# A change to a kernel

A Trainium2 kernel in raw Bass. Each change is traced through the code before it is run; then its result is given, and at the end why.

## The inputs

From the reference program:

~~~python
D_MODEL = 1024
BATCH = 1
SEQ = 512
DEPTH = 1
DEC_BATCH = 1
DEC_SEQ = 32
PAST_LEN = 256
CHUNK = 64
EPS = 1e-6
MLA_HEADS = 8
Q_LORA = 256
KV_LORA = 128
NOPE_DIM = 64
ROPE_DIM = 32
V_DIM = 64
ROPE_THETA = 10000.0
QBLK = 128
GLA_HEADS = 4
GLA_DK = 128
GLA_DV = 256
GATE_RANK = 16
GATE_TEMP = 16.0
GLA_BLOCK = 16
N_GROUPS = 4
EXPERTS_PER_GROUP = 8
N_EXPERTS = 32
TOP_K = 2
EXPERT_FF = 512
ROUTE_BLOCK = 128
IN_SPLITS = (Q_LORA, KV_LORA, ROPE_DIM, GLA_HEADS * GLA_DK, GLA_HEADS * GLA_DK, GLA_HEADS * GLA_DV, GATE_RANK, GLA_HEADS * GLA_DV, D_MODEL, D_MODEL)
IN_COLS = Q_LORA + KV_LORA + ROPE_DIM + 2 * GLA_HEADS * GLA_DK + 2 * GLA_HEADS * GLA_DV + GATE_RANK + 2 * D_MODEL
kernel_name = "streaming_mla_gla_hier_moe"
~~~

The reference program's inputs, by name, type and shape:

~~~text
x_prompt: float32 [1, 512, 1024]
x_sample: float32 [1, 32, 1024]
cache_ckv: float32 [1, 1, 256, 128]
cache_krope: float32 [1, 1, 256, 32]
state_gla: float32 [1, 1, 4, 128, 256]
w_in: float32 [1, 1024, 5552]
g_norm_mix: float32 [1, 1024]
g_qnorm: float32 [1, 256]
w_uq: float32 [1, 256, 768]
g_kvnorm: float32 [1, 128]
w_ukv: float32 [1, 128, 1024]
w_gate2: float32 [1, 16, 512]
b_gate2: float32 [1, 512]
g_gla_norm: float32 [1, 256]
w_branch_a: float32 [1, 512, 1024]
w_branch_b: float32 [1, 1024, 1024]
w_out: float32 [1, 1024, 1024]
g_norm_ffn: float32 [1, 1024]
w_router_group: float32 [1, 1024, 4]
b_router_group: float32 [1, 4]
w_router_expert: float32 [1, 1024, 32]
b_router_expert: float32 [1, 32]
w_exp_gate: float32 [1, 32, 1024, 512]
w_exp_up: float32 [1, 32, 1024, 512]
w_exp_down: float32 [1, 32, 512, 1024]
g_norm_final: float32 [1024]
~~~

## The kernel

This version passes the check below. Parts that the changes do not touch are left out, as marked.

~~~python
from contextlib import ExitStack
import numpy as np
import concourse.bass as bass
from concourse import mybir
ALU = mybir.AluOpType
ACT = mybir.ActivationFunctionType
AX = mybir.AxisListType
F32 = mybir.dt.float32
F32R = mybir.dt.float32r
BF16 = mybir.dt.bfloat16
U32 = mybir.dt.uint32
I32 = mybir.dt.int32
P = 128
D = 1024
SEQ, DEC, PAST = 512, 32, 256
TOK = SEQ + DEC
HALF = TOK // 2
NT = 5
ROWS = [P, P, P, P, DEC]
KD = D // P
EPS = 1e-6
HEADS, Q_LORA, KV_LORA, NOPE, ROPE, VD = 8, 256, 128, 64, 32, 64
QK = NOPE + ROPE
ATT_SCALE = float(1.0 / np.sqrt(QK))
GH, DK, DV, RANK = 4, 128, 256, 16
SUB = 32
GROUPS, PER_GROUP, NE, FF = 4, 8, 32, 512
SLOTS = 64
NMAIN = NE * SLOTS
NOVER = (2 * TOK) // (SLOTS + 1)
NBLK = NE + NOVER
PAIRS = NE // 2
NSETS = 3
ROUNDS = PAIRS // NSETS
assert ROUNDS * NSETS + 1 == PAIRS
SPARE = (NE - 3) % NSETS
KEYS = SEQ + PAST + DEC
BIG = 1e30
# ... lines 39 to 44 stand in the diff
for _name, _n in (("cq", Q_LORA), ("kv", KV_LORA), ("kr", ROPE), ("gq", GH * DK), ("gk", GH * DK), ("gv", GH * DV),
                  ("lr", RANK), ("gr", GH * DV), ("ga", D), ("gb", D)):
    COLS[_name] = _c
    _c += _n
CONST_AT = {}
_c = 0
for _name, _n in (("ident", P), ("tri16", P), ("causal", P), ("before", P), ("rope", TOK), ("iota4", GROUPS),
                  ("iota32", NE), ("over_base", NE), ("round", NE), ("blocks", NOVER), ("neg_lane", SLOTS), ("iota_blk", NBLK),
                  ("token", NT), ("half", 1)):
    CONST_AT[_name] = (_c, _n)
    _c += _n
NCONST = _c
def shape_constants():
    c = np.zeros((P, NCONST), np.float32)
    def put(name, a):
        at, n = CONST_AT[name]
        c[:, at:at + n] = a
    r = np.arange(P)
    put("ident", np.eye(P))
    put("tri16", (r[:, None] <= r[None, :]) / 16.0)
    put("causal", r[None, :] <= r[:, None])
    put("before", r[:, None] < r[None, :])
    half = ROPE // 2
    inv = np.float32(10000.0) ** (-np.arange(half, dtype=np.float32) / np.float32(half))
# ... lines 69 to 79 left out
    put("neg_lane", -1.0 * np.arange(SLOTS))
    put("iota_blk", ROUND + np.arange(NBLK) * float(SLOTS))
    put("token", r[:, None] + P * np.arange(NT) - float(VACANT))
    put("half", 1.0 * (r[:, None] >= SLOTS))
# ... lines 84 to 112 left out
UNITS = [(hp, i, a) for hp in range(HEADS // 2) for i in range(NT) for a in range(2)]
# ... lines 114 to 136 left out
OUT_INDEX = {(k, j): n for n, (k, j, _) in enumerate(OUT)}
# ... lines 138 to 151 left out
        self.eng, self.sem, self.n = eng, sem, 0
# ... lines 153 to 173 left out
def hT_low(engine, eng, i, hT_hi_ready, hT_hi, hT_lo, hT_f, hT_ready):
    eng.wait_ge(hT_hi_ready, i + 1)
    tok = slice(i * P, i * P + ROWS[i])
# ... lines 177 to 182 left out
def _build(nc, t, ctx):
    def sem(name):
        return ctx.enter_context(nc.semaphore(name))
# ... lines 186 to 199 left out
    R = Region(BASE)
    X = R("x_rows", [P, NT, D])
    cst = R("cst", [P, NCONST])
    mean256 = R("mean256", [P, P])
    mean128 = R("mean128", [P, P])
    ones = R("ones", [P, P])
# ... lines 206 to 225 left out
    G1 = R("gather_at", [P, NBLK])
    S1 = R("scatter_at", [P, NBLK])
# ... lines 228 to 231 left out
    RING = R.at
# ... lines 233 to 249 left out
    V = A("V", [P, 7, HEADS * VD])
# ... lines 251 to 316 left out
    assert MG >= MG0
    E_ = Region(YT)
    yT = E_("yT", [P, 8, TOK])
    mg_hi = E_("mg_hi", [P, 8, TOK], F32R)
    mg_lo = E_("mg_lo", [P, 8, TOK], F32R)
    F_ = Region(MG)
    h2 = F_("h2", [P, NT, D])
    K_ = Region(RING)
    xsb = K_("xsb", [P, D])
    xsT = K_("xsT", [P, KD, P])
    hg = K_("hg", [P, 2, FF])
    hT2 = K_("hT2", [P, 2, 4, SLOTS])
    yo = K_("yo", [P, 2, FF])
    W_ = Region(K_.at)
    parts = [W_(f"we{n}", [P, 4096]) for n in range(3 * NSETS)]
    we = [parts[1:4], parts[4:7], [parts[0], parts[7], parts[8]]]
    PART = 16384
    assert K_.at + PART >= HT and K_.at + 6 * PART <= YT and K_.at + 7 * PART <= MG and W_.at >= F_.at
    RT = W_.at
    M_ = Region(RING + 4096)
# ... lines 337 to 345 stand in the diff
    assert SQ >= AFTER_OB - 8 * TOK * 4 and SQ + 2 * TOK * 4 <= AFTER_OB
    assert M_.at <= K_.at
    zc_at = (W_.at - 9 * PART, W_.at - 9 * PART + PART // 2, W_.at - 2 * PART, W_.at - 3 * PART // 2, W_.at - PART)
    zc = [nc.alloc_sbuf_tensor_at(f"zc{n}", [P, 2, D], F32, offset=at) for n, at in enumerate(zc_at)]
    assert [parts.index(p) for p in we[SPARE]] == [0, 7, 8]
    def gate_home(n, j):
        return sg1 if n else sg0 if j < EARLY_A else sg2
    def con(name, rows=P):
        at, n = CONST_AT[name]
        return cst[0:rows, at:at + n]
    proj = ctx.enter_context(nc.psum_tensor("proj", [P, 2, 2, 512], F32))
    bank = ctx.enter_context(nc.psum_tensor("bank", [P, 4, 512], F32))
    rows = nc.dram_tensor("token_rows", (TOK, D), F32, kind="Internal").ap()
    ys = nc.dram_tensor("expert_out", (4 * TOK, FF), F32, kind="Internal").ap()
    w_in, w_uq, w_ukv = flat("w_in"), flat("w_uq"), flat("w_ukv")
    w_a, w_b, w_o = flat("w_branch_a"), flat("w_branch_b"), flat("w_out")
    w_eg = t["w_exp_gate"].rearrange("a e (p k) f -> (a e) p (k f)", p=P)
    w_eu = t["w_exp_up"].rearrange("a e (p k) f -> (a e) p (k f)", p=P)
    w_ed = t["w_exp_down"].rearrange("a e (p k) f -> (a e) p (k f)", p=P)
    def x_src(i):
# ... lines 366 to 370 left out
    we_loaded = [[sem(f"we_loaded{s}_{n}") for n in range(3)] for s in range(NSETS)]
# ... lines 372 to 421 left out
    la_ready = sem("la_ready")
    cum_done = sem("cum_done")
    bS_ready = sem("bS_ready")
    ex_arg = sem("ex_arg")
    ex_ready = sem("ex_ready")
    kq_ready = sem("kq_ready")
    att_done = sem("att_done")
    att_masked = sem("att_masked")
    attT_done = sem("attT_done")
    attT_copied = sem("attT_copied")
    kdT_done = sem("kdT_done")
    kdT_copied = sem("kdT_copied")
    S_ready = sem("S_ready")
    S_stored = sem("S_stored")
    osq_ready = sem("osq_ready")
    og_gated = sem("og_gated")
    og_ready = sem("og_ready")
    ob_high = sem("ob_high")
    ob_ready = sem("ob_ready")
# ... lines 441 to 446 stand in the diff
    x2_squared = sem("x2_squared")
    x2_copied = sem("x2_copied")
    x2_rms = sem("x2_rms")
    x2_inv = sem("x2_inv")
    h2_ready = sem("h2_ready")
    rt_exp_in = sem("rt_exp_in")
    rt_exp_out = sem("rt_exp_out")
# ... lines 454 to 460 stand in the diff
    gidx_ready = sem("gidx_ready")
    xsb_set = sem("xsb_set")
    dispatched = sem("dispatched")
    all_stored = sem("all_stored")
    more_idx = sem("more_idx")
    meta_ready = sem("meta_ready")
    xs_loaded = sem("xs_loaded")
    xsT_done = sem("xsT_done")
    xsT_copied = sem("xsT_copied")
    more_x = sem("more_x")
    more_w = sem("more_w")
    more_xT = sem("more_xT")
    more_xT_copied = sem("more_xT_copied")
    more_up = sem("more_up")
    more_silu = sem("more_silu")
    more_act = sem("more_act")
    more_hT = sem("more_hT")
    more_hT_copied = sem("more_hT_copied")
    more_down = sem("more_down")
# ... lines 480 to 533 left out
    numbers = con("rope")
# ... lines 535 to 541 left out
    def _(sp):
        def weight_source(n):
            kind, j = WT[n]
            dst = raw[n % NRAW]
            if kind == "kr":
                d3 = dst[:, :].rearrange("p (k c) -> p k c", k=KD)
                src = w_in.rearrange("(k p) c -> p k c", p=P)
                lr, k0 = COLS["lr"], COLS["kr"]
                return [(d3[:, :, 0:64], src[:, :, lr:lr + 64]), (d3[:, :, 64:96], src[:, :, k0:k0 + 32]),
                        (d3[:, :, 96:112], src[:, :, k0 + 16:k0 + 32]), (d3[:, :, 112:128], src[:, :, k0:k0 + 16])]
            if kind == "uq":
                d4 = dst[:, :].rearrange("p (k h c) -> p k h c", k=2, h=4)
                src = w_uq.rearrange("(k p) (h c) -> p k h c", p=P, c=QK)
                return [p for k in range(2) for p in (
                    (d4[:, k, :, 0:96], src[:, k, 4 * j:4 * j + 4, :]),
                    (d4[:, k, :, 96:112], src[:, k, 4 * j:4 * j + 4, 80:96]),
                    (d4[:, k, :, 112:128], src[:, k, 4 * j:4 * j + 4, 64:80]))]
# ... lines 559 to 563 left out
        def load_weights(n):
            if n >= NRAW:
                sp.wait_ge(w_split, n - NRAW + 1)
            for dst, src in weight_source(n):
                sp.dma_start(dst, src).then_inc(w_loaded[n % NRAW], 16)
        for i in range(NT):
            sp.dma_start(X[0:ROWS[i], i, :], x_src(i)).then_inc(rows_loaded[i], 16)
            if i == 0:
                sp.dma_start(cst[:, :], t["shape_constants"]).then_inc(const_loaded, 16)
# ... lines 573 to 587 left out
        sp.dma_start(b_rt[:, 0:GROUPS], t["b_router_group"].to_broadcast([P, GROUPS])).then_inc(sides_loaded, 16)
        sp.dma_start(b_rt[:, GROUPS:], t["b_router_expert"].to_broadcast([P, NE])).then_inc(sides_loaded, 16)
        sp.dma_start(w_rt[:, :, 0:GROUPS], flat("w_router_group").rearrange("(k p) c -> p k c", p=P)).then_inc(sides_loaded, 16)
        sp.dma_start(w_rt[:, :, GROUPS:GROUPS + NE], flat("w_router_expert").rearrange("(k p) c -> p k c", p=P)).then_inc(sides_loaded, 16)
        for n in range(NRAW, len(WT)):
            load_weights(n)
            if n == WT_INDEX["gr", EARLY_GR]:
# ... lines 595 to 599 left out
                zeros = S_smp[:, 0:2, :].rearrange("p a b -> p (a b)").unsqueeze(1).to_broadcast([P, 4 * TOK // P, FF])
# ... lines 601 to 609 left out
                sp.dma_start(t["gla_sample"].rearrange("a b h p v -> p (a b h) v"), S_smp[:, :, :]).then_inc(S_stored, 16)
            if 0 <= n - WT_INDEX["ga", 6] < NT:
                i = n - WT_INDEX["ga", 6]
                sp.wait_ge(ob_ready, GH)
                sp.wait_ge(mg_ready, 1)
                sp.dma_start(X[0:ROWS[i], i, :], x_src(i)).then_inc(rows_loaded[i], 16)
        def load_expert(s, part, e, cols=slice(0, 4096), done=None):
            w = (w_eg, w_eu, w_ed)[part]
            src = w[e:e + 1] if isinstance(e, int) else w[bass.ds(e, 1)]
            sp.dma_start(we[s][part][:, cols], src.rearrange("o p n -> (o p) n")[:, cols]).then_inc(done or we_loaded[s][part], 16)
        sp.wait_ge(proj_done, OUT_INDEX["wb", 7] + 1)
        sp.wait_ge(mg_ready, 8)
        for s, part in ((0, 0), (0, 1), (0, 2), (1, 0), (1, 1)):
            load_expert(s, part, s)
        sp.dma_start(g_fin[:, :], t["g_norm_final"].rearrange("(a d) -> a d", a=1).to_broadcast([P, D])).then_inc(late_loaded, 16)
        sp.dma_start(numbers, t["token_numbers"].to_broadcast([P, TOK])).then_inc(late_loaded, 16)
        sp.wait_ge(proj_done, OUT_INDEX["wo", 7] + 1)
        load_expert(2, 0, 2)
        for i in range(NT):
            sp.wait_ge(h2_ready, i + 1)
# ... lines 630 to 636 stand in the diff
            sp.wait_ge(up_done, it * (2 * NSETS) + u + 2)
            for part in range(2):
                load_expert((u + 1) % NSETS, part, it * (2 * NSETS) + u + 1 + NSETS)
            sp.wait_ge(down_done, it * (2 * NSETS) + u + 1)
            load_expert(u % NSETS, 2, it * (2 * NSETS) + u + NSETS)
        full, rest = divmod(NE - NSETS - 3, 2 * NSETS)
        sp.wait_ge(up_done, 1)
        for part in range(2):
            load_expert(0, part, NSETS)
        with sp.Fori(0, full) as it:
            for u in range(2 * NSETS):
                next_weights(it, u)
        for u in range(rest):
            next_weights(full, u)
        sp.wait_ge(down_done, NE - 5)
        load_expert((NE - 3) % NSETS, 2, NE - 3)
        sp.wait_ge(up_done, NE - 4)
        for part in range(2):
            load_expert((NE - 2) % NSETS, part, NE - 2)
        sp.wait_ge(up_done, NE - 3)
        for part in range(2):
            load_expert((NE - 1) % NSETS, part, NE - 1, slice(0, 2048))
        for part in range(2):
            load_expert((NE - 1) % NSETS, part, NE - 1, slice(2048, 4096), half_loaded[part])
# ... lines 661 to 663 left out
        load_expert((NE - 1) % NSETS, 2, NE - 1, slice(0, 2048))
        load_expert((NE - 1) % NSETS, 2, NE - 1, slice(2048, 4096), half_loaded[2])
# ... lines 666 to 689 left out
    def _(pool):
# ... lines 691 to 701 left out
        def low_output(h):
            two = slice(2 * h, 2 * h + 2)
# ... lines 704 to 706 left out
        def gate_output(h):
            two = slice(2 * h, 2 * h + 2)
# ... lines 709 to 729 left out
        pool.sem_inc(more_free, 1)
        pool.wait_ge(rows_stored, 16 * NT)
        pool.wait_ge(gidx_ready, 1)
        gather(xsb, P, xs_loaded)
        pool.wait_ge(ys_zeroed, 16)
        pool.wait_ge(gidx_ready, 2)
        pool.sem_inc(dispatched, 1)
        gather(xsb, P, xs_loaded)
        def put(it, u):
            pool.wait_ge(yo_ready, it * (2 * NSETS) + u + 1)
            pool.sem_inc(dispatched, 1)
            scatter(u % 2, ys_stored[u % 2])
        def pair(it, m):
# ... lines 743 to 745 left out
            if not last_pair(it, m):
                pool.wait_ge(gidx_ready, it * NSETS + m + 3)
                pool.sem_inc(dispatched, 1)
                gather(xsb, P, xs_loaded)
# ... lines 750 to 753 left out
        with pool.If(n_more > 0):
# ... lines 755 to 757 left out
            with pool.Fori(0, NOVER) as b:
                with pool.If(b < n_more):
                    pool.wait_ge(more_idx, b + 1)
                    pool.sem_inc(dispatched, 1)
                    gather(xsb2, SLOTS, more_x)
                    pool.wait_ge(more_yo, b + 1)
                    pool.sem_inc(dispatched, 1)
                    scatter(0, more_stored)
                    pool.wait_ge(more_stored, b * 16 + 16)
                    pool.sem_inc(more_free, 1)
        for s in range(2):
            pool.wait_ge(ys_stored[s], 16 * (PAIRS - 1))
        pool.sem_inc(all_stored, 1)
    @block.tensor
    def _(pe):
        ident = con("ident")
# ... lines 774 to 781 left out
        def add_x(slot, j):
            for i in range(NT):
                r = ROWS[i]
                for half in range(2):
                    a, b = max(i * P, half * HALF), min(i * P + r, (half + 1) * HALF)
                    if a < b:
                        pe.matmul(proj[:, slot, half, a - half * HALF:b - half * HALF], X[0:r, i, j * P:(j + 1) * P],
                                  ident[0:r, a - i * P:b - i * P], start=False, stop=False)
# ... lines 790 to 792 left out
        def product_part(kind, j, taken, part, parts):
# ... lines 794 to 801 left out
            for m, (k, w, r) in list(enumerate(terms))[part * size:(part + 1) * size]:
# ... lines 803 to 807 left out
                for half in range(2):
                    mm = pe.matmul(proj[:, slot, half, 0:HALF], w[:, at:at + P], r[:, k, half * HALF:(half + 1) * HALF],
# ... lines 810 to 815 left out
        for i in range(NT):
# ... lines 817 to 820 left out
            for k in range(KD):
                at = (k % 4) * P
                mm = pe.transpose(bank[:, 2 * (i % 2) + k // 4, at:at + r], xn[i % 2][0:r, k * P:(k + 1) * P], ident[0:r, 0:r])
# ... lines 824 to 834 left out
        for half in range(2):
            for j in range(2):
                mm = pe.matmul(bank[:, half, 0:HALF], mean256[:, :], cqs[:, j, half * HALF:(half + 1) * HALF],
# ... lines 838 to 840 left out
        for half in range(2):
            mm = pe.matmul(bank[:, 2 + half, 0:HALF], mean128[:, :], kvs[:, half * HALF:(half + 1) * HALF],
# ... lines 843 to 847 left out
        for b in range(4):
            mm = pe.transpose(bank[:, 0, b * P:(b + 1) * P], caches[:, b // 2, b % 2, :], ident)
# ... lines 850 to 852 left out
        for i in range(4):
            pe.transpose(bank[:, 1, i * P:(i + 1) * P], ckvA[:, i * P:(i + 1) * P], ident)
        pe.transpose(bank[0:DEC, 2, 0:P], ckvA[:, SEQ + PAST:KEYS], ident)
        pe.wait_ge(kpe_ready, 1)
        for i in range(4):
            pe.transpose(bank[:, 2, P + i * ROPE:P + (i + 1) * ROPE], kpeA[64:96, i * P:(i + 1) * P], ident[64:96, 64:96])
        pe.transpose(bank[0:DEC, 2, 256:256 + ROPE], kpeA[64:96, SEQ + PAST:KEYS], ident[64:96, 64:96]).then_inc(out_T, 1)
# ... lines 860 to 870 left out
        def keys(hp):
            o, slot = take("K", hp)
            for half in range(2):
                mm = pe.matmul(proj[:, slot, half, 0:KEYS // 2], w_kv[:, hp * P:(hp + 1) * P],
                               ckvA[:, half * (KEYS // 2):(half + 1) * (KEYS // 2)], start=True, stop=True)
# ... lines 876 to 896 left out
        def turn_probs(u):
# ... lines 898 to 902 left out
            for b, kr_, _ in key_blocks(i):
                mm = pe.transpose(bank[0:kr_, 2, b * r:(b + 1) * r], prob[u % 3][0:r, b * P:b * P + kr_], ident[0:r, 0:r])
# ... lines 905 to 939 left out
        for c in range(NT):
            L = ROWS[c]
# ... lines 942 to 948 left out
        def decays(c):
            L = ROWS[c]
# ... lines 951 to 954 left out
            for h in range(GH):
                mm = pe.matmul(bank[:, cum_bank(c), h * P:h * P + L], la[0:L, c, h * DK:(h + 1) * DK], con("tri16")[0:L, 0:L],
                               start=True, stop=True)
            mm.then_inc(cum_done, 1)
        def turn_values(j):
# ... lines 960 to 965 left out
            for i in range(4):
                pe.transpose(bank[:, j % 2, i * P:(i + 1) * P], gvT[j % 2][:, i * P:(i + 1) * P], ident)
            pe.transpose(bank[0:DEC, 2 + j % 2, 0:P], gvT[j % 2][:, SEQ:TOK], ident).then_inc(gvT_done, 1)
# ... lines 969 to 977 left out
        for c in range(NT):
            L = ROWS[c]
            exK, exQ2, exKd, exQ1, _ = chunk_views(L, c)
# ... lines 981 to 991 left out
            for h in range(GH):
                mm = pe.transpose(bank[0:L, 3, h * P:(h + 1) * P], exKd[:, h, :], ident)
# ... lines 994 to 997 left out
            for h in range(GH):
                mm = pe.transpose(bank[0:L, 2, h * P:h * P + L], att[0:L, h, 0:L], ident[0:L, 0:L])
# ... lines 1000 to 1024 left out
        def o_mean(h):
            o, slot = take("om", h)
            pe.wait_ge(osq_ready, h + 1)
            for half in range(2):
                for j in range(2):
                    mm = pe.matmul(proj[:, slot, half, 0:HALF], mean256[:, :], osq[h % 2][:, j, half * HALF:(half + 1) * HALF],
# ... lines 1031 to 1035 left out
        o_mean(1)
        product("wa", 4)
        o_mean(2)
        o_mean(3)
        product("ga", 5)
        product("wa", 5)
        for j in range(EARLY_A):
            product("gb", j)
            product("wb", j)
        for j in range(EARLY_A, 8):
            for kind in ("ga", "wa", "gb", "wb"):
                product(kind, j)
        for i in range(NT):
            pe.wait_ge(rows_loaded[i], 32)
        pe.wait_ge(w_rt_ready, 1)
        NL = GROUPS + NE
        pe.matmul(bank[:, 2, 0:NT * 64], ident, w_rt[:, 0, NL:NL + 1].to_broadcast([P, NT * 64]), start=True, stop=False)
        def logits(j):
            pe.wait_ge(x2T_read, j + 1 if j < 7 else 9)
            for i in range(NT):
# ... lines 1056 to 1077 stand in the diff
                if i:
                    pe.wait_ge(x2_copied, 1)
                out = bank[:, 0:2, :]
            else:
                _, slot = take("x2", i)
                out = proj[:, slot, :, :]
            for j in range(8):
                mm = pe.transpose(out[0:r, j // 4, (j % 4) * P:(j % 4 + 1) * P], yT[:, j, i * P:i * P + r], ident)
            mm.then_inc(x2_turned, 1)
        for i in range(4):
            x2_rows(i)
        pe.wait_ge(chosen, 1)
        rank = bank[:, 3, 0:NT * NE]
        totals = bank[:, 3, NT * NE:(NT + 1) * NE]
        pe.matmul(rank, before_b[:, :], picks[:, :, :].rearrange("p i e -> p (i e)"), start=True, stop=False)
        for i in range(4):
            pe.matmul(bank[:, 3, (i + 1) * NE:NT * NE].rearrange("p (i e) -> p i e", e=NE), ones_b[:, :],
                      picks[:, i:i + 1, :].to_broadcast([P, 4 - i, NE]), start=False, stop=(i == 3))
        pe.matmul(totals, ones_b[0:1, :], shift_b[0:1, :], start=True, stop=False)
        for i in range(NT):
            r = ROWS[i]
# ... lines 1099 to 1122 stand in the diff
        for s in range(2):
            row = proj[:, s, :, :].rearrange("p a b -> p (a b)")
            for i in range(NT):
                r = ROWS[i]
                mm = pe.transpose(row[:, i * P:i * P + r], last_gates[0:r, i, s:s + 1].to_broadcast([r, P]), ident[0:r, 0:r])
            mm.then_inc(gate_rows_done, 1)
        def turned(rows_):
            return rows_[:, :].rearrange("l (p k) -> l k p", k=KD)
        def up(s, cols, wg, wu, done, half=None):
            for k in range(KD):
                if half and k in (0, KD // 2):
                    half(k)
                pe.matmul(proj[0:SLOTS, s, 0, :], xsT[:, k, cols], wg[:, k * FF:(k + 1) * FF],
                          start=(k == 0), stop=(k == KD - 1))
                mm = pe.matmul(proj[64:64 + SLOTS, s, 0, :], xsT[:, k, cols], wu[:, k * FF:(k + 1) * FF],
                               start=(k == 0), stop=(k == KD - 1))
            mm.then_inc(done, 1)
        def turn_hidden(s, done):
            hidden = hg[0:SLOTS, s, :].rearrange("l (p k) -> l k p", k=4)
            for k in range(4):
                mm = pe.transpose(bank[:, 2 + s, k * SLOTS:(k + 1) * SLOTS], hidden[:, k, :], ident[0:SLOTS, 0:SLOTS])
            mm.then_inc(done, 1)
        def down(s, wd, done, half=None):
            for k in range(4):
                if half and k in (0, 2):
                    half(k)
# ... lines 1149 to 1152 left out
        def turn_rows(n):
            pe.wait_ge(xs_loaded, n)
            for k in range(KD):
                mm = pe.transpose(bank[:, k // 4, (k % 4) * P:(k % 4 + 1) * P], turned(xsb)[:, k, :], ident)
# ... lines 1157 to 1161 left out
        def pair(it, m):
# ... lines 1163 to 1165 left out
            for s in range(2):
# ... lines 1167 to 1170 left out
                up(s, slice(s * SLOTS, (s + 1) * SLOTS), w[0], w[1], up_done)
# ... lines 1172 to 1184 left out
        with pe.If(n_more > 0):
            pe.wait_ge(yo_ready, NE - 2)
            with pe.Fori(0, NOVER) as b:
                with pe.If(b < n_more):
                    pe.wait_ge(more_x, b * 16 + 16)
                    for k in range(KD):
                        mm = pe.transpose(bank[:, k // 4, (k % 4) * P:(k % 4 + 1) * P], turned(xsb2)[:, k, :], ident)
# ... lines 1192 to 1195 left out
                    up(0, slice(0, SLOTS), we[SPARE][0], we[SPARE][1], more_up)
# ... lines 1197 to 1201 left out
                    for k in range(KD):
                        mm = pe.transpose(bank[:, k // 4, (k % 4) * P:(k % 4 + 1) * P], turned(xsb)[:, k, :], ident)
# ... lines 1204 to 1210 left out
        def last_rows(s, i, start, stop):
            r = ROWS[i]
            out = pick_out(i)
            for half in range(2):
                rows_ = slice(64 * half, 64 * half + 64)
                mm = pe.matmul(out[0:r, half, :], pick[s][rows_, i * P:i * P + r], yo[rows_, s, :], start=start, stop=stop)
            if stop:
                mm.then_inc(picked, 1)
        def second_rows(i, start):
# ... lines 1220 to 1223 left out
            for half in range(2):
                pe.matmul(out[:, half, :], second[:, i - 1, :], zc[i][:, 1, half * FF:(half + 1) * FF], start=start, stop=False)
# ... lines 1226 to 1238 left out
        up(0, slice(0, SLOTS), w0[0], w0[1], up_done)
        pe.wait_ge(act_done[0], PAIRS)
        turn_hidden(0, hT2_done)
        up(1, slice(SLOTS, P), w1[0], w1[1], up_done, up_half)
# ... lines 1243 to 1264 left out
    def _(act):
        step = Steps(act, act_seq)
# ... lines 1267 to 1272 left out
        def out_of(kind, j):
# ... lines 1274 to 1278 left out
            return o, proj[:, o % 2, :, 0:HALF]
        def halves(ap):
            return ap.rearrange("p (a b) -> p a b", a=2)
        def root_mean_square(junk, src, out, done):
            step(nc.scalar.activation(junk, src, ACT.Square, accum_out=out))
# ... lines 1284 to 1314 left out
        for n, root in enumerate((rq, rk)):
            act.wait_ge(lat_mean, n + 1)
            nc.scalar.activation(halves(root[:, :]), bank[:, 2 * n:2 * n + 2, 0:HALF], ACT.Sqrt, bias=eps_col[:, :]).then_inc(lat_rms, 1)
# ... lines 1318 to 1322 left out
        for b in range(7):
            o, _ = out_of("V", b)
            r = P if b < 6 else DEC
            nc.scalar.copy(V[0:r, b, :], proj[0:r, o % 2, 0, :]).then_inc(proj_read[o % 2], 1)
        def keys(hp):
            o, _ = out_of("K", hp)
# ... lines 1329 to 1332 left out
            for a in range(2):
                last = nc.scalar.copy(kcat[hp % 2][0:NOPE, a, :].rearrange("p (c k) -> p c k", c=2),
                                      proj[64 * a:64 * a + 64, o % 2, :, 0:KEYS // 2])
            last.then_inc(proj_read[o % 2], 1)
        keys(0)
        keys(1)
        def exps(u):
            hp, i, a = UNITS[u]
            r, _, _, n = unit_shape(i)
# ... lines 1342 to 1346 left out
        def copy_turned(u):
            _, i, _ = UNITS[u]
# ... lines 1349 to 1386 left out
        for c in range(NT):
            L = ROWS[c]
# ... lines 1389 to 1396 left out
        def copy_decays(c):
            L = ROWS[c]
# ... lines 1399 to 1404 left out
        def exponentials(c):
            L = ROWS[c]
            _, _, _, exQ1, exD = chunk_views(L, c)
# ... lines 1408 to 1430 left out
        for c in range(NT):
            L = ROWS[c]
# ... lines 1433 to 1448 left out
            o, _ = out_of("og", c)
            src = proj[:, o % 2, :, :].rearrange("p a (n l) -> p (a n) l", n=4)[:, :, 0:L]
            nc.scalar.copy(gqk[:, :, c * P:c * P + L], src).then_inc(proj_read[o % 2], 1)
# ... lines 1452 to 1477 left out
        o_high(1)
        o_root(3)
        gate_value(0, "ga", 5)
        o_high(2)
        out_of("wa", 5)
        o_high(3)
        for j in range(8):
            if j >= EARLY_A:
                gate_value(0, "ga", j)
                out_of("wa", j)
            gate_value(1, "gb", j)
            out_of("wb", j)
        nc.scalar.activation(st_x[:, 1, :], st_x[:, 1, :], ACT.Sqrt)
        for j in range(7):
            o, ps = out_of("wo", j)
            nc.scalar.copy(halves(yT[:, j, :]), ps).then_inc(x2T_read, 1)
            act.wait_ge(x2T_read, j + 1)
            act.sem_inc(proj_read[o % 2], 1)
        o, ps = out_of("wo", 7)
# ... lines 1497 to 1503 stand in the diff
        nc.scalar.activation(st_x[:, 1, :], sums, ACT.Sqrt, scale=1.0 / D, bias=eps_col[:, :]).then_inc(x2_rms, 1)
        act.wait_ge(x2_inv, 1)
        def normed_row(i):
            r = ROWS[i]
            act.wait_ge(x2_turned, i + 1)
            nc.scalar.mul(h2[0:r, i, :].rearrange("p (a b) -> p a b", a=2), x2_source(i)[0:r], st_x[0:r, 4, i:i + 1])\
                .then_inc(h2_ready, 1)
        def plain_row(i):
            r = ROWS[i]
            nc.scalar.copy(X[0:r, i, :].rearrange("p (a b) -> p a b", a=2), x2_source(i)[0:r]).then_inc(x2_copied, 1)
            if i not in (0, 3):
                act.wait_ge(x2_copied, i + 1)
                act.sem_inc(proj_read[OUT_INDEX["x2", i] % 2], 1)
        normed_row(0)
        plain_row(0)
        normed_row(1)
        plain_row(1)
        for i in range(2, NT):
            normed_row(i)
# ... lines 1523 to 1559 left out
    def _(dve):
        step = Steps(dve, dve_seq)
        v = nc.vector
        def out_of(kind, j):
            o = OUT_INDEX[kind, j]
            dve.wait_ge(proj_done, o + 1)
            return o, proj[:, o % 2, :, 0:HALF]
# ... lines 1567 to 1574 left out
        v.memset(ones[:, :], 1.0)
# ... lines 1576 to 1595 left out
        for i in range(NT):
            r = ROWS[i]
            dve.wait_ge(xT_ready, i + 1)
            for b in range(2):
                src = bank[:, 2 * (i % 2) + b, :].rearrange("p (k c) -> p k c", k=4)[:, :, 0:r]
                last = v.tensor_tensor(hT_f[i][:, 4 * b:4 * b + 4, 0:r], src,
                                       g_mix[:, 4 * b:4 * b + 4].unsqueeze(2).to_broadcast([P, 4, r]), ALU.mult)
            last.then_inc(hTf_ready, 1)
# ... lines 1604 to 1618 left out
        for dst, c0, n in ((0, 0, SEQ), (SEQ + PAST, SEQ, DEC)):
            last = v.scalar_tensor_tensor(ckvA[:, dst:dst + n], kvr[:, c0:c0 + n], g_kv[:, 0:1], rk[:, c0:c0 + n],
                                          ALU.mult, ALU.mult)
        last.then_inc(ckv_ready, 1)
        o = OUT_INDEX["kr", 0]
        dve.wait_ge(proj_read[o % 2], o // 2 + 1)
        def rotate(src, outs, done):
            step.settle()
            step(v.tensor_tensor(rtmp[64:96, 0, :], src[64:96], con("rope")[64:96], ALU.mult))
            step(v.tensor_tensor(rtmp[64:96, 1, :], src[96:128], con("rope")[96:128], ALU.mult))
            step.settle()
            for dst, c0, n in outs:
                last = v.tensor_tensor(dst, rtmp[64:96, 0, c0:c0 + n], rtmp[64:96, 1, c0:c0 + n], ALU.add)
            last.then_inc(done, 1)
# ... lines 1633 to 1646 left out
        for n in range(2):
            for a in range(2):
                last = v.tensor_copy(kcat[n][64:96, a, :], kpeA[64:96, :])
        last.then_inc(kcat_pe, 1)
# ... lines 1651 to 1654 left out
        def maximum(u):
            hp, i, a = UNITS[u]
            r, _, _, n = unit_shape(i)
            dve.wait_ge(scores_ready, u + 1)
            v.tensor_reduce(stat[0:r, 1, u:u + 1], bank[0:r, u % 2, 0:n], AX.X, ALU.min).then_inc(negmax_ready, 1)
        def normalise(u):
            hp, i, a = UNITS[u]
            r, _, _, n = unit_shape(i)
# ... lines 1663 to 1667 left out
        def copy_out(w):
            hp, i, _ = UNITS[2 * w]
            r, q0, _, _ = unit_shape(i)
            dve.wait_ge(pv_done, 2 * w + 2)
            src = bank[:, 3, 0:r]
            step(v.tensor_copy(oa_hi[:, hp, q0:q0 + r], src))
            step.settle()
            v.tensor_tensor(oa_lo[:, hp, q0:q0 + r], src, oa_hi[:, hp, q0:q0 + r].bitcast(F32), ALU.subtract).then_inc(oa_done, 1)
# ... lines 1676 to 1683 left out
        for c in range(NT):
            L = ROWS[c]
# ... lines 1686 to 1691 left out
        def exponents(c):
            L = ROWS[c]
            ns = L // SUB
            exK, exQ2, exKd, _, _ = chunk_views(L, c)
# ... lines 1696 to 1702 left out
            for h in range(GH):
                step(v.tensor_tensor(exK[:, h], mid[:, h].to_broadcast([P, ns, L]),
                                     b[:, h].unsqueeze(1).to_broadcast([P, ns, L]), ALU.subtract))
            step.settle()
            step(v.tensor_scalar(ex[:, 0:GH * ns * L], ex[:, 0:GH * ns * L], EXP_CAP, None, ALU.min))
            step(v.tensor_tensor(exQ2, bs, mid.to_broadcast([P, GH, ns, SUB]), ALU.subtract))
            v.tensor_tensor(exKd, b[:, :, L - 1:L].to_broadcast([P, GH, L]), b, ALU.subtract).then_inc(ex_arg, 1)
        def decayed(c):
            L = ROWS[c]
            ns = L // SUB
            tok = slice(c * P, c * P + L)
            exK, exQ2, exKd, exQ1, _ = chunk_views(L, c)
# ... lines 1715 to 1717 left out
            for h in range(GH):
                v.tensor_tensor(exK[:, h], exK[:, h], k[:, h].unsqueeze(1).to_broadcast([P, ns, L]), ALU.mult)
# ... lines 1720 to 1730 left out
        def new_state(c):
            _, _, _, _, exD = chunk_views(ROWS[c], c)
            o, _ = out_of("st", c)
# ... lines 1734 to 1737 left out
            else:
                if c == 4:
                    dve.wait_ge(state_loaded, 16)
                for h in range(GH):
                    step(v.scalar_tensor_tensor(state[:, h, :], state[:, h, :], exD[:, h, :], new[:, h, :], ALU.mult, ALU.add))
            step.settle()
            v.nop().then_inc(S_ready, 1)
            dve.sem_inc(proj_read[o % 2], 1)
        step(v.tensor_copy(before_b[:, :], con("before")))
        dve.wait_ge(sides_loaded, 96)
        v.tensor_tensor(w_rt[:, :, :], w_rt[:, :, :], g_ffn[:, :].unsqueeze(2).to_broadcast([P, KD, 64]), ALU.mult)\
# ... lines 1749 to 1756 left out
        for c in range(NT):
            L = ROWS[c]
# ... lines 1759 to 1761 left out
            v.tensor_tensor(att[0:L, :, 0:L], bank[0:L, 1, :].rearrange("p (h l) -> p h l", h=GH)[:, :, 0:L],
                            con("causal")[0:L, 0:L].unsqueeze(1).to_broadcast([L, GH, L]), ALU.mult).then_inc(att_masked, 1)
# ... lines 1764 to 1770 left out
        def normed_output(h):
# ... lines 1772 to 1777 left out
            for n in range(2):
                last = v.scalar_tensor_tensor(og[:, n, :], og[:, n, :], g_gla[:, n:n + 1], r2[:, :], ALU.mult, ALU.mult)
            last.then_inc(og_ready, 1)
# ... lines 1781 to 1783 left out
        normed_output(1)
        normed_output(2)
        normed_output(3)
        dve.wait_ge(S_stored, 32)
        branch(0, 5)
        for j in range(8):
            if j >= EARLY_A:
                branch(0, j)
            branch(1, j)
            step(v.tensor_tensor(mtmp[:, :], mtmp[:, :], msum[j][:, :], ALU.add))
            step.settle()
            step(v.tensor_copy(mg_hi[:, j, :], mtmp[:, :]))
            step.settle()
            v.tensor_tensor(mg_lo[:, j, :], mtmp[:, :], mg_hi[:, j, :].bitcast(F32), ALU.subtract).then_inc(mg_ready, 1)
            dve.wait_ge(mg_ready, j + 1)
        def run(ins):
            step(ins)
            step.settle()
        for j in range(7):
            dve.wait_ge(x2T_read, j + 1)
# ... lines 1804 to 1814 stand in the diff
        dve.wait_ge(x2_inv, 1)
        raw_logits = bank[:, 2, 0:NT * 64].rearrange("p (i c) -> p i c", i=NT)[:, :, 0:GROUPS + NE]
        def bc(ap, n):
            return ap.unsqueeze(2).to_broadcast([P, NT, n])
        def row(name, n):
            return con(name).unsqueeze(1).to_broadcast([P, NT, n])
        def two(ap):
            return ap.unsqueeze(1).to_broadcast([P, 2, NT, NE])
        def first_max(out, val, m, iota, n):
            run(v.tensor_tensor(out, val, bc(m, n), ALU.is_equal))
            run(v.tensor_tensor(out, out, row(iota, n), ALU.mult))
            run(v.tensor_reduce(r5[2], out, AX.X, ALU.min))
            run(v.tensor_tensor(out, row(iota, n), bc(r5[2], n), ALU.is_equal))
        run(v.tensor_tensor(LG[:, :, :], raw_logits, bc(st_x[:, 4, :], GROUPS + NE), ALU.mult))
        run(v.tensor_tensor(LG[:, :, :], LG[:, :, :], b_rt[:, :].unsqueeze(1).to_broadcast([P, NT, GROUPS + NE]), ALU.add))
        G_, E_l = LG[:, :, 0:GROUPS], LG[:, :, GROUPS:]
        run(v.tensor_reduce(r5[0], G_, AX.X, ALU.max))
        v.tensor_tensor(rG, G_, bc(r5[0], GROUPS), ALU.subtract).then_inc(rt_exp_in, 1)
        first_max(rOG, G_, r5[0], "iota4", GROUPS)
        run(v.tensor_scalar(rPen, rOG, 1.0, BIG, ALU.subtract, ALU.mult))
        run(v.tensor_tensor(rE.rearrange("p i (g e) -> p i g e", g=GROUPS), E_l.rearrange("p i (g e) -> p i g e", g=GROUPS),
                            rPen.unsqueeze(3).to_broadcast([P, NT, GROUPS, PER_GROUP]), ALU.add))
        for i in range(NT):
            step(v.max(top[:, i, :], rE[:, i, :]))
        step.settle()
        for i in range(NT):
            step(v.max_index(top_at[:, i, :], top[:, i, :], rE[:, i, :]))
        step.settle()
        run(v.tensor_copy(expert[:, :, :], top_at[:, :, 0:2].rearrange("p i c -> p c i")))
        run(v.tensor_tensor(O, con("iota32").unsqueeze(1).unsqueeze(1).to_broadcast([P, 2, NT, NE]),
                            expert[:, :, :].unsqueeze(3).to_broadcast([P, 2, NT, NE]), ALU.is_equal))
        v.tensor_tensor(picks[:, :, :], O[:, 0], O[:, 1], ALU.add).then_inc(chosen, 1)
        v.tensor_tensor(rd, top[:, :, 1], top[:, :, 0], ALU.subtract).then_inc(rt_exp_in, 1)
        dve.wait_ge(ranks_done, 1)
        rank = bank[:, 3, 0:NT * NE].rearrange("p (i e) -> p i e", i=NT)
        totals = bank[:, 3, NT * NE:(NT + 1) * NE]
        run(v.tensor_scalar(extra, totals, 0.5 - SLOTS / 2, ROUND, ALU.max, ALU.add))
        run(v.tensor_tensor_scan(starts[:, 1:NE + 1], extra, con("round"), 0.0, ALU.add, ALU.subtract))
        run(v.tensor_tensor(over, starts[:, 0:NE], con("over_base"), ALU.add))
        run(v.scalar_tensor_tensor(rT, rank, float(SLOTS), over.unsqueeze(1).to_broadcast([P, NT, NE]), ALU.is_ge, ALU.mult))
        run(v.tensor_tensor(rT, rT, rank, ALU.add))
# ... lines 1856 to 1876 stand in the diff
            lane = slice(s * SLOTS, (s + 1) * SLOTS)
            last = v.tensor_scalar(gidx[lane, :], token[lane, s:s + 1], float(VACANT), None, ALU.add)
        last.then_inc(gidx_ready, 1)
        run(v.tensor_scalar(G1[:, :], token, float(VACANT), None, ALU.add))
        def gather_numbers(q, done):
            for s in range(2):
                cols = bass.ds(q * 2 + s, 1) if not isinstance(q, int) else slice(2 * q + s, 2 * q + s + 1)
                lane = slice(s * SLOTS, (s + 1) * SLOTS)
                last = v.tensor_scalar(gidx[lane, :], G1[lane, cols], 1.0, None, ALU.mult)
            last.then_inc(done, 1)
        dve.wait_ge(rt_exp_out, 2)
        run(v.tensor_reduce(r5[1], rG, AX.X, ALU.add))
        run(v.scalar_tensor_tensor(r5[2], rd, 1.0, r5[1], ALU.add, ALU.mult))
        run(v.reciprocal(gate[:, 0, :], r5[2]))
        run(v.tensor_tensor(gate[:, 1, :], gate[:, 0, :], rd, ALU.mult))
        run(v.tensor_tensor(both_gates, O[:, :, :, NE - 2:NE], gate[:, :, :].unsqueeze(3).to_broadcast([P, 2, NT, 2]), ALU.mult))
        v.tensor_tensor(last_gates[:, :, :], both_gates[:, 0], both_gates[:, 1], ALU.add).then_inc(last_gates_ready, 1)
        run(v.tensor_tensor(nbe, starts[0:1, 1:NE + 1].unsqueeze(1).to_broadcast([1, NOVER, NE]),
                            con("blocks", 1).unsqueeze(2).to_broadcast([1, NOVER, NE]), ALU.is_le))
        run(v.tensor_reduce(bef[0:1, 0:NOVER], nbe, AX.X, ALU.add))
        step(v.tensor_scalar(bef[0:1, 0:NOVER], bef[0:1, 0:NOVER], float(NE - 1), None, ALU.min))
        run(v.tensor_scalar(bef[0:1, NOVER:NOVER + 1], starts[0:1, NE:NE + 1], 1.0 / SLOTS, None, ALU.mult))
        v.tensor_copy(meta[0:1, :], bef[0:1, :]).then_inc(meta_ready, 1)
        run(v.tensor_scalar(S1[:, :], G1[:, :], 4.0, con("half"), ALU.mult, ALU.add))
        dve.wait_ge(second_done, 1)
        run(v.scalar_tensor_tensor(S1[:, :], choice, 2.0, S1[:, :], ALU.mult, ALU.add))
        dve.wait_ge(meta_ready, 1)
        dve.wait_ge(late_loaded, 32)
        for s in range(2):
            dve.wait_ge(gate_rows_done, s + 1)
            row_ = proj[:, s, :, :].rearrange("p a b -> p (a b)")[:, 0:TOK]
            last = v.scalar_tensor_tensor(pick[s][:, :], numbers, G1[:, NE - 2 + s:NE - 1 + s], row_, ALU.is_equal, ALU.mult)
        last.then_inc(picks_ready, 1)
# ... lines 1910 to 1913 left out
        def turned_rows(done):
            for b in range(2):
                last = v.tensor_tensor(xsT[:, 4 * b:4 * b + 4, :], bank[:, b, :].rearrange("p (k l) -> p k l", k=4),
                                       g_rows[:, 4 * b:4 * b + 4].unsqueeze(2).to_broadcast([P, 4, P]), ALU.mult)
            last.then_inc(done, 1)
        def rows_out(it, u):
# ... lines 1920 to 1925 left out
            cols = bass.ds(at, 1) if not isinstance(at, int) else slice(at, at + 1)
# ... lines 1927 to 1948 left out
        with dve.If(n_more > 0):
            for s in range(2):
                dve.wait_ge(ys_stored[s], 16 * (PAIRS - 1))
            dve.wait_ge(xs_loaded, 16 * PAIRS)
# ... lines 1953 to 1967 left out
        for i in range(3):
            last = v.tensor_scalar(second[:, i, :], con("ident"), gate[:, 1, i + 1:i + 2], None, ALU.mult)
        last.then_inc(turns_ready, 1)
# ... lines 1971 to 1973 left out
        def add_gated(i, c):
            r = ROWS[i]
            dve.wait_ge(rows_loaded[i], 48)
            step(v.scalar_tensor_tensor(X[0:r, i, :], zc[i][0:r, c, :], gate[0:r, c, i:i + 1], X[0:r, i, :], ALU.mult, ALU.add))
        def add_last(i):
# ... lines 1979 to 1982 left out
            v.tensor_tensor(xi, xi, pick_out(i)[0:r], ALU.add).then_inc(comb_done, 1)
# ... lines 1984 to 2017 left out
def kernel(**inputs):
# ... lines 2019 to 2023 left out
    for n, src in (("g_mix_cols", "g_norm_mix"), ("g_q_cols", "g_qnorm"), ("g_kv_cols", "g_kvnorm"), ("g_gla_cols", "g_gla_norm"),
                   ("g_ffn_cols", "g_norm_ffn")):
        arrays[n] = np.ascontiguousarray(np.asarray(inputs[src]).reshape(-1, P).T)
# ... lines 2027 to 2033 left out
    return tuple(r.results[0][f"out_{n}"] for n, _ in OUTS)
~~~

## The check

Each version is built for the chip and then run in the instruction-level simulator with its race detector on. The run must end, and the outputs must be finite and agree with the reference within bounds. A version can fail by a data race, a semaphore race, a deadlock, NaN or inf, wrong values, a read of memory that it has not written, or a refusal by the build. The simulator fills memory that was never written with NaN and refuses most reads of bytes that still belong to an earlier tile.

## Change 1, to the kernel above

~~~diff
--- before.py
+++ after.py
@@ -39,6 +39,7 @@
 EXP_CAP = 80.0
 ROUND = 1.5 * 2.0 ** 29
 VACANT = 1024
+WARM = 4
 assert SLOTS == 64 and VACANT >= TOK
 COLS = {}
 _c = 0
@@ -337,9 +338,9 @@
     slotF = M_("slotF", [P, 2, NT])
     blkF = M_("blkF", [P, 2, NT])
     neg_lane = M_("neg_lane", [P, 2, NT])
-    token_at = M_("token_at", [P, 2 * NT, NBLK])
-    second_at = M_("second_at", [P, NT, NBLK])
-    lanes = M_("lanes", [P, 2 * NT, SLOTS])
+    is_blk = M_("is_blk", [P, 2, NT, NBLK])
+    token_at = M_("token_at", [P, 2, NT, NBLK])
+    lanes = M_("lanes", [P, 2, NT, SLOTS])
     SQ = W_.at - 3 * PART
     x_sums = nc.alloc_sbuf_tensor_at("x_sums", [P, TOK], F32, offset=SQ)
     x_squares = nc.alloc_sbuf_tensor_at("x_squares", [P, TOK], F32, offset=SQ + TOK * 4)
@@ -441,6 +442,7 @@
     mg_ready = sem("mg_ready")
     w_rt_ready = sem("w_rt_ready")
     x2T_read = sem("x2T_read")
+    x2_squares_free = sem("x2_squares_free")
     x2_summed = sem("x2_summed")
     lg_done = sem("lg_done")
     x2_turned = sem("x2_turned")
@@ -454,7 +456,6 @@
     chosen = sem("chosen")
     ranks_done = sem("ranks_done")
     rows_stored = sem("rows_stored")
-    second_ready = sem("second_ready")
     second_done = sem("second_done")
     onehots_ready = sem("onehots_ready")
     maps_done = sem("maps_done")
@@ -630,7 +631,7 @@
             sp.dma_start(rows[i * P:i * P + ROWS[i], :], h2[0:ROWS[i], i, :]).then_inc(rows_stored, 16)
         sp.wait_ge(x2_turned, NT)
         load_expert(1, 2, 1)
-        sp.wait_ge(rows_stored, 16 * NT)
+        sp.wait_ge(xs_loaded, 16)
         load_expert(2, 1, 2)
         load_expert(2, 2, 2)
         def next_weights(it, u):
@@ -1056,22 +1057,16 @@
                 r = ROWS[i]
                 pe.matmul(bank[0:r, 2, i * 64:i * 64 + NL], yT[:, j, i * P:i * P + r], w_rt[:, j, 0:NL],
                           start=False, stop=False)
-        def squares_sum(src, stop):
-            for i in (4, 0, 1, 2, 3):
-                r = ROWS[i]
-                mm = pe.matmul(bank[0:r, 2, i * 64 + NL:i * 64 + NL + 1], src[:, i * P:i * P + r], ones[:, 0:1],
-                               start=False, stop=(stop and i == 3))
-            if stop:
-                mm.then_inc(lg_done, 1)
         for j in range(8):
             product("wo", j)
             if j >= 1:
                 logits(j - 1)
+        logits(7)
         pe.wait_ge(x2_summed, 1)
-        squares_sum(x_sums, False)
-        logits(7)
-        pe.wait_ge(x2_squared, 2)
-        squares_sum(x_squares, True)
+        for i in (4, 0, 1, 2, 3):
+            r = ROWS[i]
+            mm = pe.matmul(bank[0:r, 2, i * 64 + NL:i * 64 + NL + 1], x_sums[:, i * P:i * P + r], ones[:, 0:1], start=False, stop=(i == 3))
+        mm.then_inc(lg_done, 1)
         def x2_rows(i):
             r = ROWS[i]
             if i in (0, 3):
@@ -1099,24 +1094,22 @@
             mm = pe.matmul(totals, ones_b[0:r, :], picks[0:r, i, :], start=False, stop=(i == NT - 1))
         mm.then_inc(ranks_done, 1)
         x2_rows(4)
-        def on_lanes(out, n, r, values, start, stop):
-            for half in range(2):
-                rows_ = slice(half * SLOTS, (half + 1) * SLOTS)
-                mm = pe.matmul(out[rows_], lanes[0:r, n, :], values, start=start, stop=stop)
+        for _ in range(WARM):
+            pe.matmul(bank[:, 2, :], ident, cst[:, 0:512], start=True, stop=True)
+        def on_lanes(out, c, values, start, stop):
+            for i in range(NT):
+                r = ROWS[i]
+                for half in range(2):
+                    rows_ = slice(half * SLOTS, (half + 1) * SLOTS)
+                    mm = pe.matmul(out[rows_], lanes[0:r, c, i, :], values[0:r, c, i, :], start=(start and i == 0),
+                                   stop=(stop and i == NT - 1))
             return mm
         at = bank[:, 2, 0:NBLK]
-        for c in range(2):
-            pe.wait_ge(onehots_ready, c + 1)
-            for i in range(NT):
-                r = ROWS[i]
-                n = c * NT + i
-                mm = on_lanes(at, n, r, token_at[0:r, n, :], n == 0, n == 2 * NT - 1)
-        mm.then_inc(maps_done, 1)
-        pe.wait_ge(second_ready, 1)
-        for i in range(NT):
-            r = ROWS[i]
-            mm = on_lanes(bank[:, 3, 0:NBLK], NT + i, r, second_at[0:r, i, :], i == 0, i == NT - 1)
-        mm.then_inc(second_done, 1)
+        pe.wait_ge(onehots_ready, 1)
+        on_lanes(at, 0, token_at, True, False)
+        pe.wait_ge(onehots_ready, 2)
+        on_lanes(at, 1, token_at, False, True).then_inc(maps_done, 1)
+        on_lanes(bank[:, 3, 0:NBLK], 1, is_blk, True, True).then_inc(second_done, 1)
         pe.wait_ge(proj_read[0], len([o for o in range(len(OUT)) if o % 2 == 0]))
         pe.wait_ge(proj_read[1], len([o for o in range(len(OUT)) if o % 2 == 1]))
         pe.wait_ge(last_gates_ready, 1)
@@ -1497,7 +1490,7 @@
         nc.scalar.copy(yT[:, 7, 0:HALF], ps[:, 0, :]).then_inc(x2T_read, 1)
         act.wait_ge(x2T_read, 9)
         act.sem_inc(proj_read[o % 2], 1)
-        act.wait_ge(x2_summed, 1)
+        act.wait_ge(x2_squares_free, 1)
         nc.scalar.activation(x_squares[:, 0:HALF], yT[:, 7, 0:HALF], ACT.Square).then_inc(x2_squared, 1)
         act.wait_ge(lg_done, 1)
         sums = bank[:, 2, 0:NT * 64].rearrange("p (i c) -> p i c", i=NT)[:, :, GROUPS + NE]
@@ -1804,11 +1797,13 @@
             run(v.tensor_tensor(x_squares[:, :] if j else x_sums[:, :], yT[:, j, :], yT[:, j, :], ALU.mult))
             if j:
                 run(v.tensor_tensor(x_sums[:, :], x_sums[:, :], x_squares[:, :], ALU.add))
-        dve.sem_inc(x2_summed, 1)
+        dve.sem_inc(x2_squares_free, 1)
         o, ps = out_of("wo", 7)
         v.tensor_copy(yT[:, 7, HALF:TOK], ps[:, 1, :]).then_inc(x2T_read, 1)
         dve.wait_ge(x2T_read, 9)
-        v.tensor_tensor(x_squares[:, HALF:TOK], yT[:, 7, HALF:TOK], yT[:, 7, HALF:TOK], ALU.mult).then_inc(x2_squared, 1)
+        run(v.tensor_tensor(x_squares[:, HALF:TOK], yT[:, 7, HALF:TOK], yT[:, 7, HALF:TOK], ALU.mult))
+        dve.wait_ge(x2_squared, 1)
+        v.tensor_tensor(x_sums[:, :], x_sums[:, :], x_squares[:, :], ALU.add).then_inc(x2_summed, 1)
         step(v.memset(starts[:, 0:1], 0.0))
         dve.wait_ge(x2_rms, 1)
         v.reciprocal(st_x[:, 4, :], st_x[:, 1, :]).then_inc(x2_inv, 1)
@@ -1856,21 +1851,17 @@
         run(v.tensor_tensor(chosen_rank, O, two(rT), ALU.mult))
         run(v.tensor_reduce(slotF[:, :, :], chosen_rank, AX.X, ALU.add))
         run(v.scalar_tensor_tensor(slotF[:, :, :], expert[:, :, :], float(SLOTS), slotF[:, :, :], ALU.mult, ALU.add))
-        NC = 2 * NT
-        def cross(ap, n):
-            return ap.rearrange("p c i -> p (c i)").unsqueeze(2).to_broadcast([P, NC, n])
+        def across(ap, c, n):
+            return ap[:, c, :].unsqueeze(2).to_broadcast([P, NT, n])
         run(v.tensor_scalar(blkF[:, :, :], slotF[:, :, :], 0.5 - SLOTS / 2, ROUND, ALU.add, ALU.add))
         run(v.scalar_tensor_tensor(neg_lane[:, :, :], blkF[:, :, :], ROUND, slotF[:, :, :], ALU.subtract, ALU.subtract))
-        step(v.tensor_tensor(lanes[:, :, :], cross(neg_lane[:, :, :], SLOTS), con("neg_lane").unsqueeze(1).to_broadcast([P, NC, SLOTS]),
-                             ALU.is_equal))
         for c in range(2):
-            for i in range(NT):
-                last = v.tensor_scalar(token_at[:, c * NT + i, :], con("iota_blk"), blkF[:, c, i:i + 1], con("token")[:, i:i + 1],
-                                       ALU.is_equal, ALU.mult)
+            step(v.tensor_tensor(is_blk[:, c], across(blkF, c, NBLK), con("iota_blk").unsqueeze(1).to_broadcast([P, NT, NBLK]), ALU.is_equal))
+            step(v.tensor_tensor(lanes[:, c], across(neg_lane, c, SLOTS), con("neg_lane").unsqueeze(1).to_broadcast([P, NT, SLOTS]),
+                                 ALU.is_equal))
             step.settle()
-            last.then_inc(onehots_ready, 1)
-        v.tensor_tensor(second_at[:, :, :], blkF[:, 1, :].unsqueeze(2).to_broadcast([P, NT, NBLK]),
-                        con("iota_blk").unsqueeze(1).to_broadcast([P, NT, NBLK]), ALU.is_equal).then_inc(second_ready, 1)
+            v.tensor_tensor(token_at[:, c], is_blk[:, c], con("token").unsqueeze(2).to_broadcast([P, NT, NBLK]), ALU.mult)\
+                .then_inc(onehots_ready, 1)
         dve.wait_ge(maps_done, 1)
         token, choice = bank[:, 2, 0:NBLK], bank[:, 3, 0:NBLK]
         for s in range(2):
~~~

### Trace

1. The hunks, in order.
- `WARM = 4`: a constant.
- `M_` region: `token_at` and `lanes` become 4-D, `is_blk` [P,2,NT,NBLK] is added, `second_at` is removed.
- Semaphores: `x2_squares_free` is added, `second_ready` is removed.
- SP: the wait before `load_expert(2, 1, 2)` moves from `rows_stored` 80 to `xs_loaded` 16.
- PE: `squares_sum` becomes one pass over `x_sums`, after `logits(7)`.
- PE: four `WARM` matmuls go into `bank[:, 2, :]`; `on_lanes` is rewritten; the second map uses `is_blk`.
- ACT: its wait becomes `x2_squares_free`.
- DVE: the final squares are folded into `x_sums`.
- DVE: the one-hots are built per choice `c`.

2. Space in `M_`. NOVER = 1088 // 65 = 16, so NBLK = 48. The three small tiles hold 40 B each and take 64 B each. `is_blk` and `token_at` take 2·5·48·4 = 1920 B each, and `lanes` 2·5·64·4 = 2560 B. The sum is 6592 B, against 5632 B before. `M_` starts at RING+4096 and `K_.at` is RING+4096·4+2048 = RING+18432. The assert `M_.at <= K_.at` holds with about 7.7 KB to spare.

3. Aliases of `M_`. The span RING+4096 to about RING+10688 lies over `xsT` (to 8192) and part of `hg` (8192 to 12288). Could `xsT` or `hg` be written while PE still reads `lanes` or `is_blk`? DVE writes `xsT` in `turned_rows`, which in program order follows `dve.wait_ge(second_done, 1)`, and `second_done` rides on the last matmul reading the one-hots. `hg` depends on `up`, hence on `xsT`. Earlier tenants of RING are declared in left-out lines. The added 960 B extend inside the same 4 KiB that the old tiles already entered, and DVE writes there only after `chosen`, past all "wo" products.

4. The squares. DVE runs j = 0..6. At j = 0 `x_sums` is written; at j = 1..6 `x_squares` is written and added, each under `run`, which settles. Then `dve.sem_inc(x2_squares_free, 1)`. ACT waits for it and writes `x_squares[:, 0:HALF]`, so it cannot overwrite bytes that the j = 6 add still reads.

5. DVE next copies the second half of `yT[:, 7]`, waits `x2T_read` 9 (7 + 1 from ACT, 1 from DVE), and runs the second-half square with settle. `dve.wait_ge(x2_squared, 1)` covers ACT's half; only ACT now increments that semaphore, once. The last add rides `x2_summed`. Could there be a cycle? ACT needs `x2T_read` 9 and `x2_squares_free`, both issued by DVE before its wait on `x2_squared`. No cycle.

6. PE: `logits(7)` waits `x2T_read` 9, then `x2_summed` 1. The five matmuls with `ones[:, 0:1]` write column 64i+36 of bank 2. The group opened with `start=True` over columns 0..319, so `start=False` accumulates. `x_sums` now holds all eight squares, so the total equals the former two passes. `lg_done` rides on i = 3, the last issued, and the Trainium skill's tensor-engine page has matmuls completing in program order. The later load into `x_sums` bytes (`parts[6]`, expert 1 part 2) waits `x2_turned` NT, which PE raises after these reads.

7. `WARM` matmuls. Do they destroy bank 2 while someone reads it? ACT reads `sums` there and raises `x2_rms`; DVE waits for it, raises `x2_inv`, reads `raw_logits` under `run`, and only then raises `chosen`. PE waited `chosen` 1 before the ranks, so both readers are done. No two engines meet in the bank × quadrant, which is the collision rule of the Trainium skill's PSUM page.

8. Operand of `WARM`: `cst[:, 0:512]`. The constants begin ident, tri16, causal, before: 4·128 = 512 columns exactly. "rope" starts at 512, and the DMA of `token_numbers` overwrites only that part. The columns were loaded by the full `cst` DMA before PE's first transposes. Output is 512 fp32, one bank, legal. Values are finite and are never read.

9. Map group in bank 2. `on_lanes(at, 0, token_at, True, False)`: i = 0 issues `start=True` for partitions 0–63, then 64–127; these are different quadrants, so neither clear touches the other. i = 1..4 accumulate with r = 128, 128, 128, 32. For c = 1, start is false throughout, and stop falls on i = 4. The clear by the first `start` also discards `WARM`'s data from columns 0..47. `maps_done` rides on the last matmul.

10. Second map: bank 3, c = 1, `start=True`. Rank and totals lived there. DVE reads rank last in the `rT` lines under `run`, before any one-hot, and PE has passed `onehots_ready` 2. Is `is_blk[:, 1]` complete then? It was issued by `step`, then `step.settle()` ran before `token_at[:, 1]`, whose completion gives the second increment. `second_ready` therefore loses no needed ordering. DVE reads `token` in bank 2 meanwhile, a different bank.

11. DVE one-hots. c = 0: `is_blk[:, 0]`, `lanes[:, 0]`, settle, `token_at[:, 0]`, increment to 1. c = 1 repeats on disjoint bytes. `blkF` and `neg_lane` were settled by `run`. The product `is_blk` × `con("token")` is the old compare-and-multiply. Broadcasts are [P,5,48] and [P,5,64], all SBUF, starting at partition 0, so the Vector page's quadrant hang does not apply. `blkF` holds ROUND plus multiples as before. Nothing printed still names `cross`, `NC` or `second_at`.

12. SP's new wait. Expert 2 parts 1 and 2 go to `parts[7]` and `parts[8]`, which may lie over `h2`. Are the `h2` stores finished? Pool waits `rows_stored` 16·NT before its first `gather(xsb, P, xs_loaded)`, so `xs_loaded` 16 implies it. The gather's body is left out; DVE's `xs_loaded, 16 * PAIRS` shows 16 per gather. Could the second gather fill the first one's 16? It needs `gidx_ready` 2, whose gating lines are left out; Pool issued both after `rows_stored`.

13. Does that wait lock? The first gather needs `gidx_ready` 1, hence `maps_done`, `onehots_ready`, `chosen` and the rows already stored by SP. `late_loaded` DMAs were issued earlier. No step up to it needs expert 2's parts 1 or 2. The chain is acyclic.

14. Weighing: no fault is found. The riskiest new access is the `WARM` write of all of bank 2, closed by `pe.wait_ge(chosen, 1)`; next is SP's weaker-looking wait, closed by Pool's `rows_stored` wait. Residual risk sits in left-out lines. The forecast is a pass.

Verdict before the run: it passes the check (chance of passing: 90 in 100).

### Result

The version passed the check. It also gave the right result on a Trainium2 chip.

## Why change 1 passed

A near version failed with a data race:

~~~text
RaceCondition: Single-core race (core 0)
WRITE(we6_173) without proper synchronization with prior op READ(yT_158) which is PE instruction #3953, but this WRITE is only synchronized with PE instructions through #3949. The current op is SDMA packets on HWDGE queue of SP (qSPDynamicHW) engines 0,1,2,3,4,5,6,7,8,9,10,11,12,13,14,15 (#131 on engine 0).
Prior Instruction I-5537 :  PE Matmult out=[dt.float32@bank_set+1024:[[2048, 128], [1, 512]]] in=[dt.float32@yT_158_set:[[4352, 128], [1, 512]], dt.float32@cst_50_set:[[1290, 128], [1, 128]]] start_tensor_calc=True stop_tensor_calc=True tile_size=(128, 128) tile_position=(0, 0) 
[cut]
~~~

From that version to this one:

~~~diff
--- before.py
+++ after.py
@@ -1096,5 +1096,5 @@
         x2_rows(4)
         for _ in range(WARM):
-            pe.matmul(bank[:, 2, :], ident, yT[:, 0, 0:512], start=True, stop=True)
+            pe.matmul(bank[:, 2, :], ident, cst[:, 0:512], start=True, stop=True)
         def on_lanes(out, c, values, start, stop):
             for i in range(NT):
~~~

It could most easily have broken at the operand of the `WARM` matmuls. They are issued after `x2_rows(4)`, whose last transpose carries the fifth `x2_turned` increment. SP does `sp.wait_ge(x2_turned, NT)` and then `load_expert(1, 2, 1)`, whose target `we[1][2]` is `parts[6]`. The wait therefore covers reads up to that transpose and nothing issued later.

The near version read `yT[:, 0, 0:512]` there. The message names the pair: WRITE `we6` on SP's queue against READ `yT` by PE #3953, ordered only through #3949. The gap of four equals `WARM`; #3949 is likely the transpose that raises the fifth increment.

`cst[:, 0:512]` removes the overlap. `cst` is allocated from `R` before `RING = R.at`, and every `parts` tile starts at or beyond the `K_.at` from which `W_` begins, above `RING`. The late DMA into `numbers` writes `con("rope")`, which begins at column 512, after ident, tri16, causal and before (4 × 128). The rule, from the message and the code: a semaphore increment covers only instructions up to the one that carries it. The output side is held by `pe.wait_ge(chosen, 1)`, after the logits in bank 2 were read.

The trace in hindsight. The forecast was right. Steps 6 to 8 decided it: step 6 tied `parts[6]` to `x2_turned`, and step 8 checked the 512 constant columns. Step 8 tested only the `numbers` DMA, not the expert loads, against `cst`; the `RING` layout closes that. Step 14 ranked the bank-2 output first, while the near run shows the operand was the sharper risk.

Step 9 is false where it says "The clear by the first `start` also discards `WARM`'s data": the Trainium skill's PSUM page says only bits are cleared; the matmul's own overwrite replaces columns 0..47.

Step 8's loading order before PE's first transposes and step 12's gather body and `gidx_ready` gating rested on left-out lines. The pass settles SP's new wait for this run.

To carry over. When matmuls are added after the instruction whose increment frees a buffer for a DMA, check that their operands lie outside that buffer, even if their result is never read.
